# A change to a kernel

A Trainium2 kernel in Tile for eight cores. Each change is traced through the code before it is run; then its result is given, and at the end why.

## The inputs

From the reference program:

~~~python
D_MODEL = 2048
BATCH = 1
SEQ = 256
DEPTH = 2
N_A_LAYERS = DEPTH // 2
N_B_LAYERS = DEPTH - N_A_LAYERS
CONV_WIDTH = 31
N_HEADS = 16
HEAD_DIM = D_MODEL // N_HEADS
D_FF = -(-(8 * D_MODEL) // (3 * 256)) * 256
BRANCHES = ((128, 1), (512, 4), (2048, 16))
BLOCK = 128
RMS_EPS = 1e-6
LN_EPS = 1e-5
kernel_name = "yoco_conformer_dilated_alibi"
_drawn_inputs = setup_float32
def setup_float32(seed: int = 0) -> dict:
    key = jax.random.key(0)
    ks = jax.random.split(key, 24)
    D, F, W = D_MODEL, D_FF, CONV_WIDTH
    def dense(k, shape, fan_in):
        return jax.random.normal(k, shape, jnp.float32) * (fan_in ** -0.5)
    def gain(k, shape):
        return 1.0 + 0.02 * jax.random.normal(k, shape, jnp.float32)
    def bias(k, shape):
        return 0.02 * jax.random.normal(k, shape, jnp.float32)
    return {
        "x": jax.random.normal(ks[0], (BATCH, SEQ, D), jnp.float32),
        "a_norm_g": gain(ks[1], (N_A_LAYERS, D)),
        "conv_w1": dense(ks[2], (N_A_LAYERS, D, 2 * D), D),
        "conv_b1": bias(ks[3], (N_A_LAYERS, 2 * D)),
        "conv_dw": dense(ks[4], (N_A_LAYERS, W, D), W),
        "conv_dw_b": bias(ks[5], (N_A_LAYERS, D)),
        "conv_ln_g": gain(ks[6], (N_A_LAYERS, D)),
        "conv_ln_b": bias(ks[7], (N_A_LAYERS, D)),
        "conv_w2": dense(ks[8], (N_A_LAYERS, D, D), D),
        "conv_b2": bias(ks[9], (N_A_LAYERS, D)),
        "kv_norm_g": gain(ks[10], (D,)),
        "w_k": dense(ks[11], (D, D), D),
        "w_v": dense(ks[12], (D, D), D),
        "b_norm_g": gain(ks[13], (N_B_LAYERS, D)),
        "w_q": dense(ks[14], (N_B_LAYERS, D, D), D),
        "w_o": dense(ks[15], (N_B_LAYERS, D, D), D),
        "ffn_norm_g": gain(ks[16], (DEPTH, D)),
        "ffn_w_gate": dense(ks[17], (DEPTH, D, F), D),
        "ffn_w_up": dense(ks[18], (DEPTH, D, F), D),
        "ffn_w_down": dense(ks[19], (DEPTH, F, D), F),
        "final_norm_g": gain(ks[20], (D,)),
    }
def setup_float32(seed=0):
    import zlib
    import numpy as np
    out = dict(_drawn_inputs(seed))
    spreads = {}
    factors = {'a_norm_g': 3.868,
     'conv_b1': 3.753,
     'conv_ln_g': 3.528,
     'conv_ln_b': 4.124,
     'kv_norm_g': 7.289,
     'b_norm_g': 8.0,
     'ffn_norm_g': 3.105,
     'final_norm_g': 2.864}
    for name, (base, spread) in spreads.items():
        noise = np.random.default_rng([zlib.crc32(name.encode()), seed]).standard_normal(out[name].shape)
        drawn = base * np.exp(spread * noise) if base else spread * noise
        out[name] = __import__('jax').numpy.asarray(drawn.astype(out[name].dtype))
    for name, factor in factors.items():
        out[name] = (out[name] * factor).astype(out[name].dtype)
    return out
def setup_inputs():
    return {k: jnp.asarray(v).astype(jnp.bfloat16) for k, v in setup_float32(0).items()}
~~~

## The kernel

This version passes the check below. Parts that the changes do not touch are left out, as marked.

~~~python
import numpy as np
from concourse import mybir
import concourse.bass as bass
BF = mybir.dt.bfloat16
F16 = mybir.dt.float16
F32 = mybir.dt.float32
A = mybir.ActivationFunctionType
OP = mybir.AluOpType
AX = mybir.AxisListType
ET = mybir.EngineType
NC = 8
D = 2048
FF = 704
W = 31
WP = 25
P = 128
CORES = ("core_a", "core_b", "hbm")
def input_shard_spec():
    last3 = (None, None, CORES)
    return {
        "conv_dw": last3,
        "conv_dw_b": (None, CORES),
# ... lines 23 to 32 left out
        "ffn_w_up": last3,
        "ffn_w_down": (None, CORES, None),
    }
def _bias_table():
    q = np.arange(128, 256)[:, None]
    k = np.arange(256)[None, :]
    d = q - k
    mult = ((d <= 128).astype(np.float64) + (d % 4 == 0) + (d % 16 == 0)) * (d >= 0)
    lnm = np.log(np.maximum(mult, 1.0))
    out = np.zeros((8, 128, 2, 256), np.float32)
    for h in range(16):
        slope = 2.0 ** (-8.0 * (h + 1) / 16)
        out[h // 2, :, h % 2, :] = np.where(mult > 0, lnm - slope * d, -1e30)
    return out.reshape(8 * 128, 512)
def kernel(tc, ins, outs):
    nc = tc.nc
    V, S, T, G, SY = nc.vector, nc.scalar, nc.tensor, nc.gpsimd, nc.sync
# ... lines 50 to 65 left out
    with tc.sbuf_pool(name="sb", bufs=1) as pool, tc.psum_pool(name="ps", bufs=8) as pp:
        def sb(shape, dt, name, tag=None, bufs=None):
            kw = {}
            if tag:
                kw["tag"] = tag
            if bufs:
                kw["bufs"] = bufs
            return pool.tile(shape, dt, name=name, **kw)
        def bank(dt=F32):
            return pp.tile([P, 512] if dt == F32 else [P, 1024], dt, name="bank", tag="bank")
        def per_t(shape, dt, name):
            return [sb(shape, dt, f"{name}{t}") for t in range(2)]
# ... lines 78 to 91 left out
        with tc.collective(replica_groups=[list(range(8))], shared_outs=shared, sems=32) as cc, \
                tc.manual_schedule(engines={ET.PE, ET.DVE, ET.Activation, ET.Pool, ET.SP}):
            sem_i = [0]
            def send(dst, src, **pat):
                s = cc.sems[sem_i[0]]
                sem_i[0] += 1
                inc = cc.remote_dma_broadcast_einops(dst, src, remote_sem=s, **pat)
                cc.wait_inc(s, inc, acquire=[dst])
            wq_hist = []
            hold = [None]
            def after(ins_, other, why):
                tc.add_manual_dep(ins_, other.name,
                                  mybir.DependencyInfo(mybir.DependencyClass.Sync, mybir.DependencyReason.DATA),
                                  reason=why)
            deep = [3]
            rec = {}
            def wload(out, in_):
                depth = deep[0]
                ins_ = SY.dma_start(out=out, in_=in_).ins
                if hold[0] is not None:
                    after(ins_, hold[0], "leave the rings to the exchanges")
                    hold[0] = None
                if len(wq_hist) >= depth:
                    after(ins_, wq_hist[-depth], "keep the DMA rings shallow")
                wq_hist.append(ins_)
            warm = sb([P, 1], F32, "warm")
            V.memset(warm[:], 0.0)
            def table(func):
                S.activation(out=warm[:], in_=warm[:], func=func)
            x_sb = [sb([P, D], BF, f"x{t}", tag=f"xs{t}") for t in range(2)]
            k16 = sb([P, 496], F16, "k16")
            VR = [sb([P, P], BF, f"VR{i}") for i in range(5)]
            rows = {}
            pos = [0, 0, 0, 0, 0]
            def vload(eng, name, ap, n, which=0):
                rows[name] = (which, pos[which])
                eng.dma_start(out=VR[which][pos[which]:pos[which] + n, :], in_=ap)
                pos[which] += n
            ident16 = k16[:, 0:128]
            S.dma_start(out=ident16, in_=c16_d[:, 0:128])
            k32 = sb([P, P], F32, "k32")
            dwb = sb([1, 256], BF, "dwb")
            pidg = G.partition_id()
            vload(G, "b1a", ins["conv_b1"][:, bass.ds(pidg * 256, 256)].rearrange("o (c p) -> (o c) p", p=P), 2, 2)
            vload(G, "b1g", ins["conv_b1"][:, bass.ds(pidg * 256 + D, 256)].rearrange("o (c p) -> (o c) p", p=P), 2, 2)
            G.dma_start(out=dwb[:], in_=ins["conv_dw_b"][:, :])
            vload(G, "lng", ins["conv_ln_g"].rearrange("o (c p) -> (o c) p", p=P), 2, 4)
            vload(G, "lnb", ins["conv_ln_b"].rearrange("o (c p) -> (o c) p", p=P), 2, 4)
            vload(G, "b2", ins["conv_b2"].rearrange("o (c p) -> (o c) p", p=P), 2, 4)
            vload(G, "fg", ins["ffn_norm_g"].rearrange("o (c p) -> (o c) p", p=P), 4, 4)
            def late_loads():
                vload(G, "bg", ins["b_norm_g"].rearrange("o (k p) -> (o k) p", p=P), 16, 3)
                vload(G, "kvg", ins["kv_norm_g"].rearrange("(k p) -> k p", p=P), 16, 3)
            w1v = ins["conv_w1"][0].rearrange("(k p) f -> p k f", p=P)
            w1 = []
            def load_x(t):
                for hf in range(2):
                    (S if (t, hf) == (0, 1) else SY).dma_start(out=x_sb[t][:, 1024 * hf:1024 * hf + 1024],
                                 in_=ins["x"][0, t * P:(t + 1) * P, 1024 * hf:1024 * hf + 1024])
            load_x(0)
            vload(S, "ag", ins["a_norm_g"].rearrange("o (k p) -> (o k) p", p=P), 16)
            vload(S, "dw", ins["conv_dw"].rearrange("o i (c p) -> (o i c) p", p=P), 2 * W, 1)
            table(A.Silu)
            for c in range(4):
                w = sb([P, 4, 512], BF, f"w1_{c}", tag=f"wq{c}")
                for d, n in ((0, 4),) if c < 3 else ((0, 2), (2, 2)):
                    for g in (1, 0):
                        SY.dma_start(out=w[:, d:d + n, 256 * g:256 * g + 256],
                                     in_=w1v[:, 4 * c + d:4 * c + d + n, bass.ds(pid * 256 + D * g, 256)])
                w1.append(w)
            load_x(1)
            w2 = []
            w2v = ins["conv_w2"][0].rearrange("(k p) f -> p k f", p=P)
            for c in range(2):
                w = sb([P, 8, 256], BF, f"w2_{c}", tag=f"wq{4 + c}")
                for d in range(2):
                    wload(w[:, 4 * d:4 * d + 4, :], w2v[:, 8 * c + 4 * d:8 * c + 4 * d + 4, :])
                w2.append(w)
            def load_gu(l, g, depth, part=None):
                gv = ins["ffn_w_gate"][l].rearrange("(k p) f -> p k f", p=P)
                uv = ins["ffn_w_up"][l].rearrange("(k p) f -> p k f", p=P)
                c0, n, kk = ((0, 256, 4), (256, 448, 2))[g]
                deep[0] = depth
                halves = [sb([P, 8, 2 * n], BF, f"gu{l}_{g}{c}", tag=f"gu{g}{c}") for c in range(2)]
                todo = [(c, d, h) for c in range(2) for d in range(0, 8, kk) for h in range(2)]
                def some(m):
                    for c, d, h in todo[:m]:
                        ks = slice(8 * c + d, 8 * c + d + kk)
                        wload(halves[c][:, d:d + kk, h * n:(h + 1) * n], (gv, uv)[h][:, ks, c0:c0 + n])
                    del todo[:m]
                if part is None:
                    some(len(todo))
                    return halves
                some(part)
                return halves, some
            gu0a, more0 = load_gu(0, 0, 4, 5)
            gu = [gu0a, None]
            dn_more = []
            def load_dn(l):
                w = sb([P, 6, D], BF, f"dn{l}", tag="dn")
                todo = [(hf, k) for hf in range(2) for k in range(6)]
                def some(m):
                    for hf, k in todo[:m]:
                        r_ = k * P if k < 5 else FF - P
                        wload(w[:, k, 1024 * hf:1024 * hf + 1024],
                              ins["ffn_w_down"][l, r_:r_ + P, 1024 * hf:1024 * hf + 1024])
                    del todo[:m]
                some(12 if l == 0 else 11)
                if l == 1:
                    dn_more.append(some)
                return w
            mhalf = sb([P, 1], F32, "mhalf")
            V.memset(mhalf[:], -0.5)
            eps6 = sb([P, 1], F32, "eps6")
            V.memset(eps6[:], 1e-6)
            oneb = sb([P, P], BF, "oneb")
            V.memset(oneb[:], 1.0)
            invd = sb([P, 1], BF, "invd")
            V.memset(invd[:], 1.0 / D)
            ucv = sb([P, 2, 30 + 256], F16, "ucv")
            V.memset(ucv[:, :, 0:30], 0.0)
            def small(name, n=1):
                return sb([P, n], F32, name, tag=f"sm_{name}", bufs=2)
            def work(name, dt=F32, n=256, bufs=2):
                return sb([P, n], dt, name, tag=f"wk_{name}", bufs=bufs)
            def rsqrt(dst, src):
                n = src.shape[0]
                G.tensor_tensor(out=dst, in0=src, in1=mhalf[0:n, :], op=OP.pow)
            identb = sb([P, P], BF, "identb")
            V.tensor_copy(identb[:], ident16)
            VT = [None] * 5
            def vtrans(i):
                n = pos[i]
                vb = bank(BF)
                T.transpose(vb[:, 0:n], VR[i][0:n, :], identb[0:n, 0:n])
                VT[i] = sb([P, n], F32, f"VT{i}")
                V.tensor_copy(VT[i][:], vb[:, 0:n])
            def vec(name, i=0, n=1):
                w_, r_ = rows[name]
                return VT[w_][:, r_ + i:r_ + i + n]
            xo = sb([P, 2, 256], BF, "xo")
            diag = sb([P, 2, W, P], BF, "diag", tag="dn")
            xgT = sb([P, 16, 256], F16, "xgT", tag="xgT")
            ssx = [sb([P, 2], F32, f"ssx{t}") for t in range(2)]
            rBx = [None, None]
            dgx = [None, None]
            cps = [None, None]
            ps1 = [None, None]
            def x_trans_pe(t, k0, k1):
                tb = bank(BF)
                for k in range(k1 - k0):
                    T.transpose(tb[:, k * P:(k + 1) * P], x_sb[t][:, (k0 + k) * P:(k0 + k + 1) * P], identb[:])
                return tb
            def x_trans(t, k0, k1, eng):
                x_trans_ev(t, k0, k1, eng, x_trans_pe(t, k0, k1))
            def x_trans_ev(t, k0, k1, eng, tb):
                n = k1 - k0
                if eng is V:
                    V.tensor_tensor(out=xgT[:, k0:k1, t * P:(t + 1) * P],
                                    in0=tb[:, 0:n * P].rearrange("p (k n) -> p k n", k=n),
                                    in1=vec("ag", k0, n).unsqueeze(2).to_broadcast([P, n, P]), op=OP.mult)
                else:
                    for k in range(n):
                        S.activation(out=xgT[:, k0 + k, t * P:(t + 1) * P], in_=tb[:, k * P:(k + 1) * P],
                                     func=A.Copy, scale=vec("ag", k0 + k))
            def warm_up(n):
                wz = bank()
                for i in range(n):
                    T.matmul(wz[:, 0:P], lhsT=oneb[:], rhs=oneb[:], start=True, stop=True)
            def x_sq(t):
                for hf in range(2):
                    S.activation(out=r7[t][:, 1024 * hf:1024 * hf + 1024].bitcast(BF), in_=x_sb[t][:, 1024 * hf:1024 * hf + 1024],
                                 func=A.Square, scale=float(D) ** -0.5, accum_out=ssx[t][:, hf:hf + 1])
            def x_ms(t):
                ms = small("ms")
                V.tensor_scalar(out=ms[:], in0=ssx[t][:, 0:1], scalar1=ssx[t][:, 1:2], scalar2=1e-6, op0=OP.add, op1=OP.add)
                dgx[t] = small("rs")
                rsqrt(dgx[t][:], ms[:])
            def x_dg(t):
                dg = work("dg", F16, P)
                V.tensor_scalar(out=dg[:], in0=ident16, scalar1=dgx[t][:], scalar2=None, op0=OP.mult)
                dgx[t] = dg
            def x_own(t):
                G.tensor_copy(xo[:, t, :], x_sb[t][:, bass.ds(pidg * 256, 256)])
            def x_rB(t):
                ps = bank()
                T.matmul(ps[:, 0:P], lhsT=oneb[:], rhs=dgx[t][:], start=True, stop=True)
                rB = sb([P, P], F32, "rB", tag="rB", bufs=2)
                S.activation(out=rB[:], in_=ps[:, 0:P], func=A.Copy)
                rBx[t] = rB
            def taps(eng, lst):
                for c, i in lst:
                    if eng is S:
                        S.activation(out=diag[:, c, i, :], in_=identb[:], func=A.Copy, scale=vec("dw", 2 * i + c))
                    else:
                        eng.tensor_scalar(out=diag[:, c, i, :], in0=identb[:], scalar1=vec("dw", 2 * i + c), scalar2=None, op0=OP.mult)
            def w1_mm(t, cs, half=None):
                if ps1[t] is None:
                    ps1[t] = bank()
                for ch in cs:
                    order = [(kt, m) for kt in range(4 * ch, 4 * ch + 4) for m in (2, 3, 0, 1)]
                    if half is not None:
                        order = order[8 * half:8 * half + 8]
                    elif ch == 3:
                        order[8:] = [(kt, m) for m in (2, 3, 0, 1) for kt in (14, 15)]
                    for kt, m in order:
                            T.matmul(ps1[t][:, m * P:(m + 1) * P], lhsT=w1[ch][:, kt % 4, m * P:(m + 1) * P],
                                     rhs=xgT[:, kt, t * P:(t + 1) * P], start=(kt == 0 and m == 2), stop=(kt == 15),
                                     skip_group_check=True)
            def glu(t):
# ... lines 302 to 318 left out
            def conv_mm(t, cs=(0, 1)):
                if cs[0] == 0:
                    cps[t] = bank()
                    T.matmul(cps[t][:, 0:256], lhsT=oneb[0:1, :], rhs=dwb[:], start=True, stop=False, skip_group_check=True)
                pc = cps[t]
                n = W if t == 0 else WP
                for c in cs:
                    for i in range(n):
                        T.matmul(pc[:, c * P:(c + 1) * P], lhsT=ucv[:, c, t * P + i:t * P + i + P], rhs=diag[:, c, i, :],
                                 start=False, stop=(i == W - 1), skip_group_check=True)
            cv = {}
            def conv_dve(t, taps_):
# ... lines 331 to 335 left out
                for i in taps_:
                    for c in range(2):
                        src = ucv[:, c, t * P + i:t * P + i + P]
                        acc = cv["acc"][c]
                        if i == WP:
                            V.tensor_scalar(out=acc, in0=src, scalar1=vec("dw", 2 * i + c), scalar2=None, op0=OP.mult)
                        else:
                            V.scalar_tensor_tensor(out=cv["fin"][:, c * P:(c + 1) * P] if i == W - 1 else acc, in0=src,
                                                   scalar=vec("dw", 2 * i + c), in1=acc, op0=OP.mult, op1=OP.add)
            def conv_join(t):
                for c in range(2):
                    T.matmul(cps[t][:, c * P:(c + 1) * P], lhsT=cv["fin"][:, c * P:(c + 1) * P], rhs=ident16,
                             start=False, stop=True, skip_group_check=True)
            def conv_stats(t):
                pc = cps[t]
                bs = sb([P, 6], F32, "bs", tag="bs", bufs=2)
                V.bn_stats(out=bs[:], in_=pc[:, 0:256])
                mv = small("mv", 2)
                V.bn_aggr(out=mv[:], in_=bs[:])
                mvi = V.scalar_tensor_tensor(out=mv[:, 1:2], in0=mv[:, 0:1], scalar=mv[:, 0:1], in1=mv[:, 1:2], op0=OP.mult, op1=OP.add)
                rec['mv', t] = mvi.ins
                send(r0[t][:], mv[:], repeat="R p f -> S p R f")
# ... lines 358 to 374 left out
            def ln_mm(t):
                zc, dl = lnp[t]
                tb = bank()
                for c in range(2):
                    T.matmul(tb[:, c * P:(c + 1) * P], lhsT=zc[:, c * P:(c + 1) * P], rhs=dl[:], start=True, stop=True)
                lnp[t] = tb
            def ln_b(t):
                tb = lnp[t]
                zs = work("zs", F16)
                for c in range(2):
                    rec['zs', t] = S.activation(out=zs[:, c * P:(c + 1) * P], in_=tb[:, c * P:(c + 1) * P], func=A.Silu,
                                 scale=vec("lng", c), bias=vec("lnb", c)).ins
                    if t == 0:
                        send(r1[t][:, :, c * P:(c + 1) * P], zs[:, c * P:(c + 1) * P], repeat="R p f -> S p R f")
                if t == 1:
                    send(r1[t][:], zs[:], repeat="R p f -> S p R f")
            hh = [[None, None] for _ in range(4)]
            def square(h32):
                sq = work("sq", BF)
                S.activation(out=sq[:], in_=h32, func=A.Square)
                return sq
            def stats(sq, dst):
                pst = bank()
                for c in range(2):
                    T.matmul(pst[:, 0:1], lhsT=sq[:, c * P:(c + 1) * P], rhs=invd[:], start=(c == 0), stop=(c == 1))
                sp = small("sp")
                V.tensor_scalar(out=sp[:], in0=pst[:, 0:1], scalar1=1e-6 / NC, scalar2=None, op0=OP.add)
                send(dst[:], sp[:], repeat="R p f -> S p R f")
# ... lines 403 to 419 left out
                pay = work("pay", F16)
                for c in range(2):
                    V.tensor_scalar(out=h1[:, c * P:(c + 1) * P], in0=ps[:, c * P:(c + 1) * P], scalar1=vec("b2", c),
                                    scalar2=None, op0=OP.add)
                for c in range(2):
                    rec['p2', t] = V.tensor_scalar(out=pay[:, c * P:(c + 1) * P], in0=h1[:, c * P:(c + 1) * P], scalar1=vec("fg", c),
                                    scalar2=None, op0=OP.mult).ins
                send(r2[t][:], pay[:], repeat="R p f -> S p R f")
                hh[1][t] = h1
                return square(h1[:])
            def rstd_a(s_):
                s = small("st")
                V.tensor_reduce(out=s[:], in_=s_[:].rearrange("p r o -> p o r"), axis=AX.X, op=OP.add)
                rs = small("rs")
                rsqrt(rs[:], s[:])
                return rs
            def rstd_b(rs):
                dg = work("dg", F16, P)
                V.tensor_scalar(out=dg[:], in0=ident16, scalar1=rs[:], scalar2=None, op0=OP.mult)
                return dg
            def rstd_bcast(dg):
                ps = bank()
                T.matmul(ps[:, 0:P], lhsT=oneb[:], rhs=dg[:], start=True, stop=True)
                rB = sb([P, P], F32, "rB", tag="rB", bufs=2)
                S.activation(out=rB[:], in_=ps[:, 0:P], func=A.Copy)
                return rB
            def act_rhs(r, kt):
                return r[:, kt // 2, (kt % 2) * P:(kt % 2 + 1) * P]
            act = [None, None]
            last_mm = [None]
            GU = {"g0": (0, (0, 128)), "u0": (0, (256, 384)), "gx": (1, (256, 384)), "ux": (1, (640, 768)),
                  "g1": (1, (0, 128)), "u1": (1, (512,))}
            def gu_mm(r, wt, name, regs=(0, 1), ps=None):
                tl_, cols = GU[name]
                ps = ps or bank()
                for reg, col in enumerate(cols):
                    if reg not in regs:
                        continue
                    for kt in range(16):
                        T.matmul(ps[:, reg * P:(reg + 1) * P], lhsT=wt[tl_][kt // 8][:, kt % 8, col:col + P],
                                 rhs=act_rhs(r, kt), start=(kt == 0), stop=(kt == 15))
                return ps
            pair = [None, None]
            def gu_pair(r, wt, kts):
                if kts[0] == 0:
                    pair[:] = [bank(), bank()]
                for kt in kts:
                    for b_, name in enumerate(("gx", "ux")):
                        tl_, cols = GU[name]
                        for reg, col in enumerate(cols):
                            T.matmul(pair[b_][:, reg * P:(reg + 1) * P], lhsT=wt[tl_][kt // 8][:, kt % 8, col:col + P],
                                     rhs=act_rhs(r, kt), start=(kt == 0 and reg == 0), stop=(kt == 15), skip_group_check=True)
            gst = {}
            def both(rB):
                return rB[:].unsqueeze(1).to_broadcast([P, 2, P])
            def halves2(ap):
                return ap.rearrange("p (a n) -> p a n", a=2)
            def gu_ev(t, ps, name, rB):
                at = act[t]
                if name in ("g0", "g1", "gx"):
                    g = work("g")
                    s = work("s")
                    gst[t, name] = s
                    V.tensor_tensor(out=halves2(g[:]), in0=halves2(ps[:, 0:256]), in1=both(rB), op=OP.mult)
                    S.activation(out=s[:], in_=g[:], func=A.Tanh, scale=0.5)
                    if name == "gx":
                        w = work("w")
                        gst[t, "w"] = w
                        V.tensor_tensor(out=w[0:64, 0:P], in0=ps[64:128, P:2 * P], in1=rB[64:128, :], op=OP.mult)
                        V.scalar_tensor_tensor(out=s[64:128, P:2 * P], in0=s[0:64, P:2 * P], scalar=1.0, in1=g[0:64, P:2 * P],
                                               op0=OP.add, op1=OP.mult)
                        V.scalar_tensor_tensor(out=s[:, 0:P], in0=s[:, 0:P], scalar=1.0, in1=g[:, 0:P],
                                               op0=OP.add, op1=OP.mult)
                    else:
                        V.scalar_tensor_tensor(out=s[:], in0=s[:], scalar=1.0, in1=g[:], op0=OP.add, op1=OP.mult)
                elif name == "u0":
                    u = work("u")
                    V.tensor_tensor(out=halves2(u[:]), in0=halves2(ps[:, 0:256]), in1=both(rB), op=OP.mult)
                    V.scalar_tensor_tensor(out=at[:, 0:2 * P], in0=gst[t, "g0"][:], scalar=0.5, in1=u[:],
                                           op0=OP.mult, op1=OP.mult)
                elif name == "ux":
                    u = work("u")
                    w = gst[t, "w"]
                    s = gst[t, "gx"]
                    V.tensor_tensor(out=u[0:64, 0:P], in0=ps[64:128, 0:P], in1=rB[64:128, :], op=OP.mult)
                    V.tensor_tensor(out=u[64:128, 0:P], in0=ps[0:64, P:2 * P], in1=rB[0:64, :], op=OP.mult)
                    V.tensor_tensor(out=u[64:128, P:2 * P], in0=ps[64:128, P:2 * P], in1=rB[64:128, :], op=OP.mult)
                    V.tensor_tensor(out=w[64:128, P:2 * P], in0=ps[0:64, 0:P], in1=rB[0:64, :], op=OP.mult)
                    V.scalar_tensor_tensor(out=at[:, 4 * P:5 * P], in0=s[:, 0:P], scalar=0.5, in1=u[:, 0:P],
                                           op0=OP.mult, op1=OP.mult)
                    V.scalar_tensor_tensor(out=at[64:128, 5 * P:6 * P], in0=s[64:128, P:2 * P], scalar=0.5,
                                           in1=u[64:128, P:2 * P], op0=OP.mult, op1=OP.mult)
                else:
                    w = gst[t, "w"]
                    V.tensor_tensor(out=w[64:128, 0:P], in0=ps[0:64, 0:P], in1=rB[0:64, :], op=OP.mult)
                    V.tensor_tensor(out=w[0:64, P:2 * P], in0=ps[64:128, 0:P], in1=rB[64:128, :], op=OP.mult)
                    V.scalar_tensor_tensor(out=at[:, 2 * P:4 * P], in0=gst[t, "g1"][:], scalar=0.5, in1=w[:],
                                           op0=OP.mult, op1=OP.mult)
            def new_act(t):
                act[t] = sb([P, 6 * P], F16, "act", tag="act", bufs=2)
                G.memset(act[t][0:64, 5 * P:6 * P], 0.0)
            ev = [0]
            def evac(dst, src):
                ev[0] ^= 1
                if ev[0]:
                    rec['ev'] = V.tensor_copy(dst, src).ins
                else:
                    rec['ev'] = S.activation(out=dst, in_=src, func=A.Copy).ins
            dsrc = [None, None]
            kord = [(0, 1, 4, 5, 2, 3)]
            def dn0(t, w, bs=(0, 1, 2, 3)):
                if bs[0] == 0:
                    dsrc[t] = sb([P, 16 * P], F16, f"s3_{t}", tag=f"xs{t}")
                src = dsrc[t]
                pss = [bank() for b in bs]
                for kts in (kord[0][:4], kord[0][4:]):
                    for b, ps in zip(bs, pss):
                        for j in range(4):
                            ct = 4 * b + j
                            for kt in kts:
                                T.matmul(ps[:, j * P:(j + 1) * P], lhsT=w[:, kt, ct * P:(ct + 1) * P],
                                         rhs=act[t][:, kt * P:(kt + 1) * P], start=(kt == kord[0][0] and j == 0), stop=(kt == kord[0][5]),
                                         skip_group_check=True)
                        if kts[-1] == kord[0][5]:
                            evac(src[:, b * 512:(b + 1) * 512], ps[:])
                if bs[-1] == 3:
                    send(r3[t][:], src[:].rearrange("p (s f) -> p s f", s=8), rearrange="R p S f -> S p R f")
            def reduce0(t):
                ps = bank()
                for R in range(8):
                    T.matmul(ps[:, 0:256], lhsT=ident16, rhs=r3[t][:, R, :], start=(R == 0), stop=(R == 7))
                h2 = hh[1][t]
                pay = work("pay", F16)
                V.tensor_tensor(out=h2[:], in0=ps[:, 0:256], in1=hh[1][t][:], op=OP.add)
                rec['p4', t] = V.tensor_copy(pay[:], h2[:]).ins
                send(r4[t][:], pay[:], repeat="R p f -> S p R f")
                hh[2][t] = h2
                return square(h2[:])
            wqkv = {}
            def load_qkv(which, cs=(0, 1)):
                kv = ins["w_k"].rearrange("(k p) f -> p k f", p=P)
                vv = ins["w_v"].rearrange("(k p) f -> p k f", p=P)
                qv = ins["w_q"][0].rearrange("(k p) f -> p k f", p=P)
                for src, nm, a in ((kv, "k", 2), (qv, "q", 0), (vv, "v", 4)):
                    if nm not in which:
                        continue
                    for c in cs:
                        w = sb([P, 8, 256], BF, f"w{nm}{c}", tag=f"wq{a + c}")
                        for d in range(2):
                            wload(w[:, 4 * d:4 * d + 4, :], src[:, 8 * c + 4 * d:8 * c + 4 * d + 4, :])
                        wqkv[a + c] = w
            def fold_qkv(i, ks):
                w = wqkv[i]
                nm = "bg" if i < 2 else "kvg"
                for k in ks:
                    if k % 8 > 4:
                        S.activation(out=w[:, k, :].bitcast(F16), in_=w[:, k, :], func=A.Copy, scale=vec(nm, (i % 2) * 8 + k))
                        continue
                    V.tensor_scalar(out=w[:, k, :].bitcast(F16), in0=w[:, k, :], scalar1=vec(nm, (i % 2) * 8 + k),
                                    scalar2=None, op0=OP.mult)
            qT = sb([P, 2, 256], F16, "qT")
            kT = sb([P, 2, 256], F16, "kT")
            vv_ = [sb([P, 256], F16, f"v{t}") for t in range(2)]
            def qk_mm(t, a):
                ps = bank()
                for c in range(2):
                    for kt in range(16):
                        w = wqkv[2 * a + kt // 8]
                        T.matmul(ps[:, c * P:(c + 1) * P], lhsT=w[:, kt % 8, c * P:(c + 1) * P].bitcast(F16),
                                 rhs=act_rhs(r4[t], kt), start=(kt == 0), stop=(kt == 15))
                return ps
            def qk_ev(t, a, ps, rB):
                dst = (qT, kT)[a]
                V.tensor_tensor(out=dst[:, :, t * P:(t + 1) * P], in0=ps[:, 0:256].rearrange("p (a n) -> p a n", a=2),
                                in1=rB[:].unsqueeze(1).to_broadcast([P, 2, P]), op=OP.mult)
            vps = [None, None]
            def v_mm(t, kts):
                if vps[t] is None:
                    vps[t] = bank()
                for kt in kts:
                    T.matmul(vps[t][:, 0:256], lhsT=act_rhs(r4[t], kt), rhs=wqkv[4 + kt // 8][:, kt % 8, :].bitcast(F16),
                             start=(kt == 0), stop=(kt == 15))
            def v_ev(t, rs):
                V.tensor_scalar(out=vv_[t][:], in0=vps[t][:, 0:256], scalar1=rs[:], scalar2=None, op0=OP.mult)
            def scores(t):
                nk = (t + 1) * P
                pss = []
                for h in range(2):
                    ps = bank()
                    T.matmul(ps[:, 0:nk], lhsT=qT[:, h, t * P:(t + 1) * P], rhs=kT[:, h, 0:nk], start=True, stop=True)
                    pss.append(ps)
                lg = sb([P, 2, 256], F32, "lg", tag="lg", bufs=1)
                pe = sb([P, 2, 256], F32, "pe", tag="pe", bufs=1)
                pn = sb([P, 2, 256], F16, "pn", tag="pn", bufs=2)
                nm = small("nm", 2)
                den = small("den", 2)
                rd = small("rd", 2)
                for h in range(2):
                    V.scalar_tensor_tensor(out=lg[:, h, 0:nk], in0=pss[h][:, 0:nk], scalar=float(P) ** -0.5,
                                           in1=btab[:, h, 256 - nk:256], op0=OP.mult, op1=OP.add)
                    V.tensor_reduce(out=nm[:, h:h + 1], in_=lg[:, h, 0:nk], axis=AX.X, op=OP.max, negate=True)
                    S.activation(out=pe[:, h, 0:nk], in_=lg[:, h, 0:nk], func=A.Exp, bias=nm[:, h:h + 1],
                                 accum_out=den[:, h:h + 1])
                for h in range(2):
                    V.reciprocal(out=rd[:, h:h + 1], in_=den[:, h:h + 1])
                    V.tensor_scalar(out=pn[:, h, 0:nk], in0=pe[:, h, 0:nk], scalar1=rd[:, h:h + 1], scalar2=None, op0=OP.mult)
                return pn
            pvt = [None, None]
            def pv_t(t, pn):
                tb = bank(F16)
                nb = t + 1
                for h in range(2):
                    for kb in range(nb):
                        T.transpose(tb[:, (h * nb + kb) * P:(h * nb + kb + 1) * P], pn[:, h, kb * P:(kb + 1) * P], ident16)
                pT = work("pT", F16, 512)
                S.activation(out=pT[:, 0:2 * nb * P], in_=tb[:, 0:2 * nb * P], func=A.Copy)
                pvt[t] = pT
            def pv(t):
                pT = pvt[t]
                nb = t + 1
                ps = bank()
                for h in range(2):
                    for kb in range(nb):
                        T.matmul(ps[:, h * P:(h + 1) * P], lhsT=vv_[kb][:, h * P:(h + 1) * P],
                                 rhs=pT[:, (h * nb + kb) * P:(h * nb + kb + 1) * P], start=(kb == 0), stop=(kb == nb - 1))
                at = work("att", F16)
                rec['att', t] = V.tensor_copy(at[:], ps[:, 0:256]).ins
                send(r5[t][:], at[:], repeat="R p f -> S p R f")
            def load_wo():
                w = sb([P, 16, 256], BF, "wo", tag="xgT")
                v = ins["w_o"][0].rearrange("(k p) f -> p k f", p=P)
                for c in range(4):
                    wload(w[:, 4 * c:4 * c + 4, :], v[:, 4 * c:4 * c + 4, :])
                return w
            wops = [None, None]
            def wo_mm(t, w, cs):
                if wops[t] is None:
                    wops[t] = bank()
                ps = wops[t]
                for c in cs:
                    for kt in range(16):
                        T.matmul(ps[:, c * P:(c + 1) * P], lhsT=w[:, kt, c * P:(c + 1) * P], rhs=act_rhs(r5[t], kt),
                                 start=(kt == 0), stop=(kt == 15))
            def wo_out(t):
                ps = wops[t]
                h3 = work("u")
                pay = work("pay", F16)
                V.tensor_tensor(out=h3[:], in0=ps[:, 0:256], in1=hh[2][t][:], op=OP.add)
                for c in range(2):
                    rec['p6', t] = V.tensor_scalar(out=pay[:, c * P:(c + 1) * P], in0=h3[:, c * P:(c + 1) * P],
                                                   scalar1=vec("fg", 2 + c), scalar2=None, op0=OP.mult).ins
                send(r6[t][:], pay[:], repeat="R p f -> S p R f")
                h3h = work("h3h", F16)
                V.tensor_copy(h3h[:], h3[:])
                return square(h3[:]), h3h
            def tok_res(t, h3h):
                tb = bank(F16)
                for c in range(2):
                    T.transpose(tb[:, c * P:(c + 1) * P], h3h[:, c * P:(c + 1) * P], ident16)
                h3t = work("h3t", F16)
                V.tensor_copy(h3t[:], tb[:, 0:256])
                send(r6b[t][:], h3t[:], rearrange="R (S t) c -> S (R t) c")
            def dn1_out(t, c0, n, src, ps):
                if c0 == 1792:
                    S.activation(out=src[:, c0:c0 + n], in_=ps[:, 0:n], func=A.Copy)
                elif t == 1 and c0 == 1536:
                    V.tensor_copy(src[:, c0:c0 + n], ps[:, 0:n])
                else:
                    evac(src[:, c0:c0 + n], ps[:, 0:n])
                if t == 1 and c0 in (512, 1536, 1792):
                    h_ = {512: slice(0, 1024), 1536: slice(1024, 1792), 1792: slice(1792, 2048)}[c0]
                    send(r7[t][:, h_], src[:, h_], rearrange="R (S t) c -> S (R t) c")
            def dn1(t, w, bs=(0, 1, 2, 3)):
                if bs[0] == 0:
                    dsrc[t] = sb([P, D], F16, f"s7_{t}", tag=f"xs{t}")
                src = dsrc[t]
                blk = [(512 * b, 512) for b in bs]
                if t == 1:
                    blk[3:] = [(1536, 256), (1792, 256)]
                for grp in ((blk[:2], blk[2:]) if len(blk) > 2 else (blk,)):
                    pss = [bank() for b in grp]
                    for kts in (kord[0][:4], kord[0][4:]) if grp[0][0] == 0 else (kord[0],):
                        for (c0, n), ps in zip(grp, pss):
                            for kt in kts:
                                T.matmul(ps[:, 0:n], lhsT=act[t][:, kt * P:(kt + 1) * P], rhs=w[:, kt, c0:c0 + n],
                                         start=(kt == kord[0][0]), stop=(kt == kord[0][5]))
                            if kts[-1] == kord[0][5]:
                                dn1_out(t, c0, n, src, ps)
                if t == 0 and bs[-1] == 3:
                    send(r7[t][:], src[:], rearrange="R (S t) c -> S (R t) c")
            fps = [None, None]
            frs = [None, None]
            def final_gain():
                ps = bank()
                T.matmul(ps[:, 0:256], lhsT=k16[0:8, 368:496], rhs=g8[:], start=True, stop=True)
                S.activation(out=gF[:], in_=ps[:, 0:256], func=A.Copy)
            def final_b(t, js):
                if js[0] == 0:
                    fps[t] = bank()
                    T.matmul(fps[t][:, 0:256], lhsT=ident16, rhs=r6b[t][:], start=True, stop=False, skip_group_check=True)
                ps = fps[t]
                for j in js:
                    T.matmul(ps[:, 0:256], lhsT=k16[:, 240 - 16 * j:368 - 16 * j], rhs=r7[t][:, 256 * j:256 * j + 256],
                             start=False, stop=(j == 7), skip_group_check=True)
                if js[-1] == 7:
                    ss = small("fss")
                    sj = work("fsj", BF)
                    S.activation(out=sj[:], in_=ps[:, 0:256], func=A.Square, accum_out=ss[:])
                    frs[t] = ss
            def final_c(t):
                p2 = bank()
                T.matmul(p2[:, 0:1], lhsT=k32[:], rhs=frs[t][:], start=True, stop=True)
                og = work("fog")
                V.tensor_tensor(out=og[:], in0=fps[t][:, 0:256], in1=gF[:], op=OP.mult)
                ms = small("fms")
                ob = work("fob", BF)
                if t == 1:
                    S.activation(out=ms[:], in_=p2[:, 0:1], func=A.Sqrt, bias=eps6[:])
                    rs = small("frs")
                    V.reciprocal(out=rs[:], in_=ms[:])
                    V.tensor_scalar(out=ob[:], in0=og[:], scalar1=rs[:], scalar2=None, op0=OP.mult)
                else:
                    V.tensor_scalar(out=ms[:], in0=p2[:, 0:1], scalar1=1e-6, scalar2=None, op0=OP.add)
                    rs = small("frs")
                    rsqrt(rs[:], ms[:])
                    V.tensor_scalar(out=ob[:], in0=og[:], scalar1=rs[:], scalar2=None, op0=OP.mult)
                if t == 0:
                    send(r8[t], ob[:], repeat="R (j t) c -> S (R t) (j c)", sizes={"j": 8})
                else:
                    for hf in range(4):
                        send(r8[t][:, 512 * hf:512 * hf + 512], ob[32 * hf:32 * hf + 32, :],
                             repeat="R (j t) c -> S (R t) (j c)", sizes={"j": 2})
            def store(t):
                for i, (c0, c1) in enumerate(((0, 2048),) if t == 0 else ((0, 512), (512, 1024), (1024, 1536), (1536, 2048))):
                    (SY, S)[i % 2].dma_start(out=out[0, t * P:(t + 1) * P, c0:c1], in_=r8[t][:, c0:c1])
            warm_up(26)
            tl = [(c, i) for c in range(2) for i in range(W)]
            x_sq(0)
            xt = [x_trans_pe(0, 0, 4)]
            vtrans(0)
            xt += [x_trans_pe(0, 4, 8), x_trans_pe(0, 8, 12), x_trans_pe(0, 12, 16)]
            x_trans_ev(0, 0, 4, V, xt[0])
            x_trans_ev(0, 4, 8, V, xt[1])
            x_ms(0)
            x_trans_ev(0, 8, 12, S, xt[2])
            x_trans_ev(0, 12, 16, V, xt[3])
            x_dg(0)
            vtrans(1)
            V.tensor_scalar(out=vec("dw", 0, 2 * W), in0=vec("dw", 0, 2 * W), scalar1=0.5, scalar2=None, op0=OP.mult)
            taps(V, tl[:4])
            w1_mm(0, [0, 1])
            vtrans(2)
            x_rB(0)
            b1gh = sb([P, 2], F32, "b1gh")
            taps(V, tl[4:11])
            taps(S, tl[19:23])
            w1_mm(0, [2])
            V.tensor_scalar(out=b1gh[:], in0=vec("b1g", 0, 2), scalar1=0.5, scalar2=None, op0=OP.mult)
            taps(V, tl[11:17])
            taps(S, tl[23:28])
            taps(G, tl[30:40])
            w1_mm(0, [3])
            glu(0)
            taps(S, tl[54:])
            taps(V, tl[17:19] + tl[28:30] + tl[40:54])
            x_own(0)
            x_own(1)
            x_trans(1, 0, 8, S)
            x_trans(1, 8, 16, V)
            conv_mm(0)
            conv_stats(0)
            vtrans(4)
            x_sq(1)
            hold[0] = rec['mv', 0]
            more0(3)
            gu[1], more1 = load_gu(0, 1, 4, 1)
            x_ms(1)
            w1_mm(1, [0, 1])
            w1_mm(1, [2], 0)
            ln_a(0)
            ln_mm(0)
            x_dg(1)
            w1_mm(1, [2], 1)
            ln_b(0)
            x_rB(1)
# ... lines 805 to 858 left out
            fold_qkv(2, range(8))
            kord[0] = (4, 5, 2, 3, 0, 1)
            gu_mm(r2[1], gu, "gx", (1,), gx)
            rB1 = rstd_bcast(dg)
# ... lines 863 to 988 left out
~~~

## The check

Each version is built for the chip and then run in the instruction-level simulator with its race detector on. The run must end, and the outputs must be finite and agree with the reference within bounds. A version can fail by a data race, a semaphore race, a deadlock, NaN or inf, wrong values, a read of memory that it has not written, or a refusal by the build. The simulator fills memory that was never written with NaN and refuses most reads of bytes that still belong to an earlier tile. Tile gives a tile its slot at its first write; tiles of one tag take their slots in the order in which the code first writes them, while other ready work may be reordered; a deadlock over slots is found when the kernel is built. The race detector takes semaphore waits and drains, with what follows from them, as order. Queue order serves between TensorE's matmuls and transposes, except in the row-tile case below; on another engine it does not order a compute instruction's write after an earlier compute instruction's read, whatever the distance. It also counts as data races, when nothing orders them, two engines on one PSUM bank and 32-partition quadrant, reads included; two matmuls from different row tiles of one tiling mode into one bank and quadrant; and two Pool instructions in which different Q7 cores both read or both write the same 16 partitions, the cores being counted from each operand's start partition. A wait on an engine's compute instruction covers its earlier compute instructions. Most reads of SBUF or PSUM bytes last written under another tensor's name are refused, padding included.

## Change 1, to the kernel above

~~~diff
--- before.py
+++ after.py
@@ -192,9 +192,10 @@
                 todo = [(hf, k) for hf in range(2) for k in range(6)]
                 def some(m):
                     for hf, k in todo[:m]:
+                        lo = 64 if k == 5 else 0
                         r_ = k * P if k < 5 else FF - P
-                        wload(w[:, k, 1024 * hf:1024 * hf + 1024],
-                              ins["ffn_w_down"][l, r_:r_ + P, 1024 * hf:1024 * hf + 1024])
+                        wload(w[lo:P, k, 1024 * hf:1024 * hf + 1024],
+                              ins["ffn_w_down"][l, r_ + lo:r_ + P, 1024 * hf:1024 * hf + 1024])
                     del todo[:m]
                 some(12 if l == 0 else 11)
                 if l == 1:
@@ -537,8 +538,9 @@
                         for j in range(4):
                             ct = 4 * b + j
                             for kt in kts:
-                                T.matmul(ps[:, j * P:(j + 1) * P], lhsT=w[:, kt, ct * P:(ct + 1) * P],
-                                         rhs=act[t][:, kt * P:(kt + 1) * P], start=(kt == kord[0][0] and j == 0), stop=(kt == kord[0][5]),
+                                lo = 64 if kt == 5 else 0
+                                T.matmul(ps[:, j * P:(j + 1) * P], lhsT=w[lo:P, kt, ct * P:(ct + 1) * P],
+                                         rhs=act[t][lo:P, kt * P:(kt + 1) * P], start=(kt == kord[0][0] and j == 0), stop=(kt == kord[0][5]),
                                          skip_group_check=True)
                         if kts[-1] == kord[0][5]:
                             evac(src[:, b * 512:(b + 1) * 512], ps[:])
~~~

### Trace

1. The hunks, in order:
 - Hunk 1, `load_dn`, inner `some`: adds `lo`, which is 64 for k == 5 and 0 otherwise. The DMA destination becomes `w[lo:P, k, ...]` and the source `ffn_w_down[l, r_+lo:r_+P, ...]`. It touches tag "dn" for l = 0 and l = 1, on the SP queue through `wload`.
 - Hunk 2, `dn0`: both matmul operands are cut to `[lo:P]` for kt == 5. It touches `w`, `act[t]` and the bank in `ps`. `dn1` is not in the diff.

2. Load shapes. FF = 704, so for k = 5 `r_` = 704 - 128 = 576. With lo = 64 the source rows are 640..703, 64 rows, and the destination is partitions 64..127. For k = 0, r_ = 0 and lo = 0, giving rows 0..127. For k = 4 the rows are 512..639. Together these cover 0..703 once. Both sides of the k = 5 DMA are 64 by 1024, so no access leaves its bounds. There are still 12 calls per layer (`some(12 if l == 0 else 11)`, the last through `dn_more`), so `wq_hist` keeps its length. The partition of each surviving row is unchanged.

3. Does `dn0` lose a product? Before, partitions 0..63 of slot 5 held rows 576..639 again, and `G.memset(act[t][0:64, 5 * P:6 * P], 0.0)` made that half contribute zero. The live half is written by `V.scalar_tensor_tensor(out=at[64:128, 5 * P:6 * P], ...)`. The cut drops only zero terms, so the values agree.

4. Is the 64-row matmul legal, and does it race? Both operands start at partition 64 with 64 partitions. The Trainium skill's TensorE page takes the row tile from the operands' start partition, at 0/32/64/96, so 64 fits. In the first trip of `dn0` (kts 0, 1, 4, 5; j = 0) three 128-row matmuls are followed by one 64-row matmul into the same bank. Could that count as two row tiles? The race rule names different row tiles of one tiling mode. Every kt = 5 matmul is at row 64, and the others are full-height, a different mode. The same page has matmuls start and complete in program order. The suspicion closes.

5. Accumulation flags in `dn0`. `start` needs `kt == kord[0][0] and j == 0`. The printed orders begin with 0 or 4, so the start stays on a full-height matmul over the same output columns and all four quadrants. `stop` falls on 3 or 1. A kt = 5 output spans all 128 output partitions as before, since M is still 128 columns of `w`. Nothing changes in the bank's bits.

6. Who else reads the tile that `load_dn` fills? `load_dn(l)` also serves l = 1, as `if l == 1: dn_more.append(some)` shows. Layer 1's consumer is `dn1`, with `T.matmul(ps[:, 0:n], lhsT=act[t][:, kt * P:(kt + 1) * P], rhs=w[:, kt, c0:c0 + n], ...)`. At kt = 5 the moving operand is `w[:, 5, c0:c0+n]`, all 128 partitions. The first block is c0 = 0, n = 512, with kt = 5 fourth in (0, 1, 4, 5) or second in (4, 5, 2, 3). Later blocks read the same half, up to column 2047.

7. Which write fills partitions 0..63 of slot 5 in the layer-1 tile? Its printed writers are the twelve `wload` calls; k = 0..4 fill slots 0..4, and k = 5 now fills partitions 64..127 only. Nothing printed memsets the rest. Slot 5 is bytes 5·2048·2 = 20480 to 24575 of each partition. The other printed tenants of tag "dn" are `diag`, at 2·31·128·2 = 15872 bytes, which ends below 20480, and the layer-0 tile, whose slot 5 is cut the same way. So no printed tile ever wrote those bytes in partitions 0..63.

8. Does the zero half of `act` protect the read? `act[t][0:64, 5P:6P]` is zero, but the matmul still reads the unwritten moving operand. The simulator holds NaN there, and 0 times NaN is NaN. Before the change the duplicate rows 576..639 kept it finite. The zero padding does not close this one. The call sites of `dn1` are left out, but it is the layer-1 down projection, and it feeds `r7` and the output.

9. Weighing. Loads, row-tile legality and `dn0` values hold. The certain fault, on every schedule, is `dn1` at kt = 5 reading 64 partitions of weights that nothing wrote. The NaN that would follow is a consequence of that read. The forecast is a failure by reading memory never written, met in the second layer's down projection.

Verdict before the run: it reads memory that it has not written, or goes out of bounds (chance of passing: 3 in 100).

### Result

The version read memory that it had not written, or went out of bounds.

~~~text
concourse.bass_interp.WorkerFailure: Worker process crashed during simulation: 1 (exit code 1), 2 (exit code 1), 3 (exit code 1), 4 (exit code 1), 5 (exit code 1), 6 (exit code 1), 7 (exit code 1), 8 (exit code 1)
Worker 1 raised RuntimeError: Attempt to read data for sbuf tensor dn1_1867 (id: 180) accessed memory that's partially uninitialized
(The other workers' errors are in this exception's `raised`, and on stderr.)
~~~

## Trying a fix

Steps 6 and 7 found it: `dn1_1867` is the tile `f"dn{l}"` for l = 1, partly uninitialized in slot 5, and `dn1` reads it full-height. The repair must give `dn1` the `[lo:P]` cut on both operands that `dn0` has; reloading the rows would undo the change.

~~~diff
--- before.py
+++ after.py
@@ -704,5 +704,6 @@
                         for (c0, n), ps in zip(grp, pss):
                             for kt in kts:
-                                T.matmul(ps[:, 0:n], lhsT=act[t][:, kt * P:(kt + 1) * P], rhs=w[:, kt, c0:c0 + n],
+                                lo = 64 if kt == 5 else 0
+                                T.matmul(ps[:, 0:n], lhsT=act[t][lo:P, kt * P:(kt + 1) * P], rhs=w[lo:P, kt, c0:c0 + n],
                                          start=(kt == kord[0][0]), stop=(kt == kord[0][5]))
                             if kts[-1] == kord[0][5]:
~~~

At kt = 5 `dn1` now reads only partitions 64 to 127, which the load wrote, and drops only products with the zero half of `act`. The output still covers 128 partitions, so start and stop flags act as before. The new risk is a 64-row matmul among full-height ones in one bank, as `dn0` already has. A left-out reader of slot 5, or a race that the first fault hid, remains possible but unlikely. Chance of passing: 90 in 100.

The patched version passed the check.

The pass confirms that the cut in `dn1` cures the fault and that 64-row and full-height matmuls may share its banks; the patched version was not run on a chip. It adds no order and gives up no printed part of the change. The sentence before the patch, "reloading the rows would undo the change", is too wide: full rows for l = 1 alone would undo only the layer-1 load, and would be another place to mend.

## Why change 1 failed

The check refuses a plain matmul's read of memory that was never written, and a zero in the other operand does not excuse the read; the check's text lists a read of memory that the version has not written among the failures. Before the change the full 128-row load of slot 5 wrote the half that `dn1` multiplies by zero, so the read was covered.

On a chip the matmul would multiply leftover SBUF bytes by the zeros in `act[t][0:64, 5 * P:6 * P]`: harmless if those bytes are finite, NaN if they decode as NaN or inf. What they hold is not settled here (not run).

The trace in hindsight. The forecast was right, and step 6 decided it; steps 7 and 8 hold too. Step 7 spoke of printed writers only, and step 8 rested on left-out call sites of `dn1`; the message settles the first, and the pass with only `dn1` cut settles that `dn1` was the reader. On the row-tile question of step 4 the failing run reported nothing. The patched version keeps those matmuls, adds the same form in `dn1`, and passed.

To carry over. When a shared loader is narrowed to drop padding rows, list every consumer of the tiles it returns, for each layer, and check that each one's operand is narrowed too, or that something else writes the dropped rows of that tile before the read; a zero in the other operand does not make unwritten weights readable.
